# A change to a kernel

A Trainium2 kernel in Tile. Each change is traced through the code before it is run; then its result is given, and at the end why.

## The inputs

From the reference program:

~~~python
D_MODEL = 1024
BATCH = 1
SEQ = 512
DEPTH = 2
N_A_LAYERS = DEPTH // 2
N_B_LAYERS = DEPTH - N_A_LAYERS
D_FF = 256 * ((8 * D_MODEL // 3 + 255) // 256)
CONV_WIDTH = 3
HEAD_DIM = 64
N_HEADS = D_MODEL // (2 * HEAD_DIM)
Q_BLOCK = 128
EPS = 1e-6
LAMBDA_STD = 0.1
kernel_name = "yoco_shortconv_diffattn_macaron"
_drawn_inputs = setup_inputs
def setup_inputs(seed: int = 0) -> dict:
    key = jax.random.key(seed)
    ks = jax.random.split(key, 20)
    f32 = jnp.float32
    nrm = lambda k, shape, fan_in: jax.random.normal(k, shape, f32) * (fan_in ** -0.5)
    return {
        "x": jax.random.normal(ks[0], (BATCH, SEQ, D_MODEL), f32),
        "g_norm": 1.0 + 0.02 * jax.random.normal(ks[1], (DEPTH, 6, D_MODEL), f32),
        "w_ffn_gate": nrm(ks[2], (DEPTH, 2, D_MODEL, D_FF), D_MODEL),
        "w_ffn_up": nrm(ks[3], (DEPTH, 2, D_MODEL, D_FF), D_MODEL),
        "w_ffn_down": nrm(ks[4], (DEPTH, 2, D_FF, D_MODEL), D_FF),
        "w_conv_in": nrm(ks[5], (N_A_LAYERS, D_MODEL, 3 * D_MODEL), D_MODEL),
        "w_conv": nrm(ks[6], (N_A_LAYERS, CONV_WIDTH, D_MODEL), CONV_WIDTH),
        "w_conv_out": nrm(ks[7], (N_A_LAYERS, D_MODEL, D_MODEL), D_MODEL),
        "g_kv": 1.0 + 0.02 * jax.random.normal(ks[8], (D_MODEL,), f32),
        "w_kv": nrm(ks[9], (D_MODEL, 2 * D_MODEL), D_MODEL),
        "w_q": nrm(ks[10], (N_B_LAYERS, D_MODEL, D_MODEL), D_MODEL),
        "lambda_q1": LAMBDA_STD * jax.random.normal(ks[11], (N_B_LAYERS, HEAD_DIM), f32),
        "lambda_k1": LAMBDA_STD * jax.random.normal(ks[12], (N_B_LAYERS, HEAD_DIM), f32),
        "lambda_q2": LAMBDA_STD * jax.random.normal(ks[13], (N_B_LAYERS, HEAD_DIM), f32),
        "lambda_k2": LAMBDA_STD * jax.random.normal(ks[14], (N_B_LAYERS, HEAD_DIM), f32),
        "g_subln": 1.0 + 0.02 * jax.random.normal(ks[15], (N_B_LAYERS, 2 * HEAD_DIM), f32),
        "w_o": nrm(ks[16], (N_B_LAYERS, D_MODEL, D_MODEL), D_MODEL),
    }
def setup_inputs(seed=0):
    import zlib
    import numpy as np
    out = dict(_drawn_inputs(seed))
    spreads = {}
    factors = {'g_kv': 3.571, 'lambda_k2': 2.741, 'g_subln': 5.225}
    for name, (base, spread) in spreads.items():
        noise = np.random.default_rng([zlib.crc32(name.encode()), seed]).standard_normal(out[name].shape)
        drawn = base * np.exp(spread * noise) if base else spread * noise
        out[name] = __import__('jax').numpy.asarray(drawn.astype(out[name].dtype))
    for name, factor in factors.items():
        out[name] = (out[name] * factor).astype(out[name].dtype)
    return out
~~~

## The kernel

This version passes the check below.

~~~python
import math
from contextlib import ExitStack
import concourse.bass as bass
import concourse.tile as tile
from concourse import mybir
from concourse.masks import make_identity
from concourse._compat import with_exitstack
F32 = mybir.dt.float32
F32R = mybir.dt.float32r
BF16 = mybir.dt.bfloat16
AF = mybir.ActivationFunctionType
ALU = mybir.AluOpType
AX = mybir.AxisListType
PSUM = bass.MemoryType.PSUM
P = 128
D = 1024
S = 512
FF = 2816
NK = D // P
NF = FF // P
NH = 8
HD = 64
EPS = 1e-6
CHUNKS = [(0, 7), (7, 14), (14, 22)]
HALVES = [(0, 256), (256, 512)]
FULL = (0, 512)
HEAD_PAIRS = 3
TAIL = 4
POST_FIRST = 4
WUNITS = 7
TEMPS = 4
HALF_TEMPS = 10
RAW = 2
LAMBDA_INIT = 0.8 - 0.6 * math.exp(-0.3 * 1)
MASKED = -3.0e38
@with_exitstack
def yoco_kernel(ctx: ExitStack, tc, i, out):
    nc = tc.nc
    const = ctx.enter_context(tc.tile_pool(name="const", bufs=1))
    xpool = ctx.enter_context(tc.tile_pool(name="xpool", bufs=1))
    apool = ctx.enter_context(tc.tile_pool(name="apool", bufs=5 * NK))
    mpool = ctx.enter_context(tc.tile_pool(name="mpool", bufs=1))
    wraw = ctx.enter_context(tc.tile_pool(name="wraw", bufs=RAW))
    wsp = ctx.enter_context(tc.tile_pool(name="wsp", bufs=WUNITS))
    tpool = ctx.enter_context(tc.tile_pool(name="tpool", bufs=1))
    small = ctx.enter_context(tc.tile_pool(name="small", bufs=4))
    rpool = ctx.enter_context(tc.tile_pool(name="rpool", bufs=1))
    def slot(dtype, name):
        return apool.tile([P, S], dtype, tag="a", name=name)
    def parts_of(name):
        return slot(F32R, name + "_hi"), slot(F32R, name + "_lo")
    def large(dtype, name):
        return mpool.tile([P, 4, 2 + S], dtype, tag="l", name=name, bufs=2)
    def temp(n=S, name="t"):
        if n <= S // 2:
            return tpool.tile([P, S // 2], F32, tag="th", name=name, bufs=HALF_TEMPS)[:, :n]
        return tpool.tile([P, S], F32, tag="t", name=name, bufs=TEMPS)[:, :n]
    ps = ctx.enter_context(tc.tile_pool(name="ps", bufs=6, space=PSUM))
    pst = ctx.enter_context(tc.tile_pool(name="pst", bufs=2, space=PSUM))
    nc.scalar.preload_act_table_set("abs_reciprocal_sqrt_and_small")
    halves = {}
    for n in (D, 2 * HD):
        halves[n] = const.tile([P, P], F32, name=f"half{n}")
        nc.vector.memset(halves[n], -0.5 / n)
    eps = const.tile([P, 1], F32, name="eps")
    nc.vector.memset(eps, EPS)
    gn = const.tile([P, 12, NK], F32, name="gn")
    nc.scalar.dma_start(gn, i["gn"])
    gkv = const.tile([P, NK], F32, name="gkv")
    nc.scalar.dma_start(gkv, i["gkv"])
    wcv = const.tile([P, NK, 3], F32, name="wcv")
    nc.scalar.dma_start(wcv, i["wcv"])
    gsub = const.tile([P, 1], F32, name="gsub")
    nc.scalar.dma_start(gsub, i["gsub"])
    x = xpool.tile([P, NK, S], F32, name="x")
    for k in range(0, NK, 2):
        nc.sync.dma_start(x[:, k : k + 2, :256], i["x"][:, k : k + 2, :256])
    half_g = const.tile([P, 12, NK], F32, name="half_g")
    nc.vector.tensor_scalar_mul(half_g, gn, 0.5)
    def pair_of_units(name):
        hi = wsp.tile([P, 1024], F32R, tag="whi", name=name + "hi")
        lo = wsp.tile([P, 1024], F32R, tag="wlo", name=name + "lo")
        return hi, lo
    def unit(src, n):
        raw = wraw.tile([P, 1024], F32, tag="raw", name="raw")
        nc.sync.dma_start(raw[:, :n], src)
        hi, lo = pair_of_units("w")
        nc.scalar.copy(hi[:, :n], raw[:, :n])
        nc.vector.tensor_tensor(lo[:, :n], raw[:, :n], hi.bitcast(F32)[:, :n], op=ALU.subtract)
        return hi, lo
    def split(dst_hi, dst_lo, src, on_act=True):
        if on_act:
            nc.scalar.copy(dst_hi, src)
        else:
            nc.vector.tensor_copy(dst_hi, src)
        nc.vector.tensor_tensor(dst_lo, src, dst_hi.bitcast(F32), op=ALU.subtract)
    def products(acc, pairs, first=True, last=True):
        n = len(pairs)
        for j, (wh, wl, ah, al) in enumerate(pairs):
            nc.tensor.matmul(acc, wh, ah, start=first and j == 0, stop=False)
            nc.tensor.matmul(acc, wh, al, start=False, stop=False)
            nc.tensor.matmul(acc, wl, ah, start=False, stop=last and j == n - 1)
    def cols(u, k):
        return u[0][:, k * P : (k + 1) * P], u[1][:, k * P : (k + 1) * P]
    def sums(us, t):
        return [ps.tile([P, S], F32, tag="ps", name="acc")[:, : t[1] - t[0]] for _ in us]
    def projects(us, h, t, accs=None, ks=None, nk=None):
        accs = accs or sums(us, t)
        for k in ks or range(len(h)):
            hh, hl = h[k]
            for u, acc in zip(us, accs):
                pair = cols(u, k) + (hh[:, t[0] : t[1]], hl[:, t[0] : t[1]])
                products(acc, [pair], k == 0, k == (nk or len(h)) - 1)
        return accs
    def project(u, h, t):
        return projects([u], h, t)[0]
    def inv_rms(total, dst, n, by_log=False):
        y = temp(n, "n_y")
        if by_log:
            nc.scalar.activation(y, total, AF.Ln, bias=eps, scale=-2.0)
            nc.scalar.activation(y, y, AF.Exp, scale=-0.5)
        else:
            nc.scalar.activation(y, total, AF.Abs_reciprocal_sqrt, bias=eps, scale=-2.0)
        q = temp(n, "n_q")
        nc.scalar.square(q, y)
        nc.vector.scalar_tensor_tensor(q, total, -0.5 * EPS, q, op0=ALU.add, op1=ALU.mult)
        nc.vector.scalar_tensor_tensor(dst, q, 1.5, y, op0=ALU.add, op1=ALU.mult)
    def squares_of(accs, src, m):
        acc = accs[m % 2]
        if m < 2:
            nc.scalar.square(acc, src)
        else:
            sq = temp(src.shape[-1], "sq")
            nc.scalar.square(sq, src)
            nc.vector.tensor_tensor(acc, acc, sq, op=ALU.add)
    def total_of(accs, n):
        tot = pst.tile([P, S], F32, tag="st", name="tot")[:, :n]
        for j, acc in enumerate(accs):
            nc.tensor.matmul(tot, halves[D], acc, start=j == 0, stop=j == 1)
        return tot
    def new_h():
        return [parts_of("h") for _ in range(NK)]
    class Prenorm:
        def __init__(self, gi):
            self.gi, self.h = gi, new_h()
            self.r2 = rpool.tile([P, S], F32, tag="r2", name="r2")
        def hi(self, k, t):
            a, b = t
            nc.scalar.mul(self.h[k][0][:, a:b], x[:, k, a:b], gn[:, self.gi, k : k + 1])
        def lo(self, k, t):
            a, b = t
            hh, hl = self.h[k]
            nc.vector.scalar_tensor_tensor(
                hl[:, a:b],
                x[:, k, a:b],
                gn[:, self.gi, k : k + 1],
                hh.bitcast(F32)[:, a:b],
                op0=ALU.mult,
                op1=ALU.subtract,
            )
        def rest(self, t):
            a, b = t
            accs = [rpool.tile([P, S // 2], F32, tag=z, name=z) for z in ("xacc0", "xacc1")]
            for k in range(NK):
                squares_of(accs, x[:, k, a:b], k)
            inv_rms(total_of(accs, b - a), self.r2[:, a:b], b - a)
    class Store:
        def hi(self, k, t):
            a, b = t
            nc.sync.dma_start(out[:, k, a:b], x[:, k, a:b])
        def lo(self, k, t):
            pass
        def rest(self, t):
            pass
    def post(f, r1, c, t, after, ks=range(NK)):
        a, b = t
        for k in ks:
            d = temp(b - a, "d")
            nc.vector.scalar_tensor_tensor(d, f[k][:, a:b], c[:, k : k + 1], r1, op0=ALU.mult, op1=ALU.mult)
            nc.vector.tensor_tensor(x[:, k, a:b], x[:, k, a:b], d, op=ALU.add)
            after.hi(k, t)
            if k > 0:
                after.lo(k - 1, t)
        if k == NK - 1:
            after.lo(k, t)
    def run(steps):
        for _ in steps:
            pass
    def closing(groups, c, after, then, step=2):
        f = [slot(F32, "f") if p is None else p for p in groups.parts]
        faccs = [rpool.tile([P, S], F32, tag=z, name=z) for z in ("facc0", "facc1")]
        def finish(ms, t):
            a, b = t
            for m, acc in zip(ms, groups(ms, t)):
                if groups.parts[m] is None:
                    nc.scalar.copy(f[m][:, a:b], acc)
                else:
                    nc.vector.tensor_tensor(f[m][:, a:b], f[m][:, a:b], acc, op=ALU.add)
                squares_of([z[:, a:b] for z in faccs], f[m][:, a:b], m)
        def rms(t):
            a, b = t
            for m in range(NK - TAIL, NK):
                finish([m], t)
            r1 = temp(b - a, "r1")
            inv_rms(total_of([z[:, a:b] for z in faccs], b - a), r1, b - a)
            return r1
        for m in range(0, NK - TAIL, step):
            finish(range(m, m + step), FULL)
        one, two = HALVES
        post(f, rms(one), c, one, after)
        r1 = rms(two)
        ahead = then(one)
        next(ahead, None)
        after.rest(one)
        post(f, r1, c, two, after, range(POST_FIRST))
        next(ahead, None)
        post(f, r1, c, two, after, range(POST_FIRST, NK))
        run(ahead)
        after.rest(two)
        run(then(two))
    class Groups:
        def __init__(self, load, a, parts=None):
            self.load, self.a, self.units, self.begun = load, a, {}, ()
            self.parts = parts or [None] * NK
        def __call__(self, ms, t):
            for m in ms:
                if m not in self.units:
                    self.units[m] = self.load(m)
            us = [self.units[m] for m in ms]
            if self.begun and list(ms) == [0]:
                return projects(us, self.a, t, *self.begun)
            return projects(us, self.a, t)
        def begin(self, ks):
            if not self.begun:
                self.units[0] = self.load(0)
                self.begun = sums([0], FULL), None
            projects([self.units[0]], self.a, FULL, self.begun[0], ks, NK)
            self.begun = self.begun[0], range(ks[-1] + 1, NK)
    def ffn(l, s, h, pn, extra=None):
        r2 = pn.r2
        parts = [None] * NK
        load = lambda m: (unit(i["wg"][l, s, m], 1024), unit(i["wu"][l, s, m], 1024))
        us, act = [], []
        def gate(accs, t, a):
            p, q = t
            n = q - p
            g, up = accs
            gs = temp(n, "gs")
            nc.vector.tensor_tensor(gs, g, r2[:, p:q], op=ALU.mult)
            us = temp(n, "us")
            nc.vector.tensor_tensor(us, up, r2[:, p:q], op=ALU.mult)
            nc.scalar.activation(gs, gs, AF.Silu)
            nc.vector.tensor_tensor(us, us, gs, op=ALU.mult)
            split(a[0][:, p:q], a[1][:, p:q], us)
        def start():
            us.extend(load(m) for m in range(HEAD_PAIRS))
            act.extend(parts_of("act") for _ in range(HEAD_PAIRS))
        def head(t, first=False):
            if not us:
                start()
            if first:
                accs = [project(u, h, t) for m in range(2) for u in us[m]]
            else:
                accs = projects([*us[0], *us[1]], h, t)
            yield
            gate(accs[:2], t, act[0])
            gate(accs[2:], t, act[1])
            yield
            for m in range(2, HEAD_PAIRS):
                gate(projects(us[m], h, t), t, act[m])
        def body(after, then):
            for ci, (m0, m1) in enumerate(CHUNKS):
                a = act if ci == 0 else []
                for m in range(m0 + len(a), m1):
                    a.append(parts_of("act"))
                    gate(projects(load(m), h, FULL), FULL, a[-1])
                n = m1 - m0
                down = Groups(lambda m: unit(i["wd"][l, s, m][:, m0 * P : m1 * P], n * P), a, parts)
                if ci == 0 and extra is not None:
                    extra()
                if ci == len(CHUNKS) - 1:
                    closing(down, half_g[:, 6 * l + (1 if s == 0 else 5), :], after, then)
                    continue
                for m in range(NK):
                    (acc,) = down([m], FULL)
                    if parts[m] is None:
                        parts[m] = slot(F32, "f")
                        nc.scalar.copy(parts[m], acc)
                    else:
                        nc.vector.tensor_tensor(parts[m], parts[m], acc, op=ALU.add)
        head.start = start
        return head, body
    def conv(l, h, pn):
        r2 = pn.r2
        rr = rpool.tile([P, S], F32, tag="rr", name="rr")
        y, us, cus = [], [], []
        load = lambda m: [unit(i["wci"][j * NK + m], 1024) for j in (1, 2, 0)]
        def tile_of(m, t, accs):
            p, q = t
            n = q - p
            c, u, b = accs
            cs = temp(n, "cs")
            nc.scalar.copy(cs, c)
            if m == 0:
                nc.scalar.square(rr[:, p:q], r2[:, p:q])
            if p == 0:
                if m % 4 == 0:
                    z = large(F32, "cu")
                    nc.vector.memset(z[:, :, 0:2], 0.0)
                    cus.extend(z[:, k, :] for k in range(4))
                y.append(parts_of("y"))
            cu = cus[m]
            v = cu[:, 2 + p : 2 + q]
            nc.vector.tensor_tensor(v, u, cs, op=ALU.mult)
            nc.vector.tensor_tensor(v, v, rr[:, p:q], op=ALU.mult)
            z = temp(n, "z")
            nc.scalar.mul(z, v, wcv[:, m, 2:3])
            nc.vector.scalar_tensor_tensor(z, cu[:, 1 + p : 1 + q], wcv[:, m, 1:2], z, op0=ALU.mult, op1=ALU.add)
            nc.vector.scalar_tensor_tensor(z, cu[:, p:q], wcv[:, m, 0:1], z, op0=ALU.mult, op1=ALU.add)
            nc.vector.tensor_tensor(z, z, b, op=ALU.mult)
            nc.vector.tensor_tensor(z, z, r2[:, p:q], op=ALU.mult)
            split(y[m][0][:, p:q], y[m][1][:, p:q], z)
        def head(t):
            if t[0] == 0:
                us.extend(load(m) for m in range(2))
            accs = projects(us[0], h, t)
            yield
            tile_of(0, t, accs)
            yield
            tile_of(1, t, projects(us[1], h, t))
        def body(after, then):
            for m in range(2, NK):
                tile_of(m, FULL, projects(load(m), h, FULL))
            closing(Groups(lambda m: unit(i["wco"][m], 1024), y), gn[:, 6 * l + 3, :], after, then)
        return head, body
    def attention(l, h, pn, xkv):
        c = const
        ident = c.tile([P, P], F32, name="ident")
        make_identity(nc, ident)
        ident16 = c.tile([P, P], BF16, name="ident16")
        nc.vector.tensor_copy(ident16, ident)
        mask = c.tile([P, P], BF16, name="mask")
        nc.gpsimd.memset(mask, 0.0)
        nc.gpsimd.affine_select(
            out=mask, in_=mask, compare_op=ALU.is_ge, fill=MASKED, base=0, pattern=[[-1, P]], channel_multiplier=1
        )
        gs = c.tile([P, 1], F32, name="gs")
        nc.vector.tensor_scalar_mul(gs, gsub, 1.0 - LAMBDA_INIT)
        lam = temp(4 * HD, "lam")
        nc.scalar.dma_start(lam, i["lam"].broadcast_to([P, 4 * HD]))
        lprod = temp(2 * HD, "lprod")
        nc.vector.tensor_tensor(lprod, lam[:, : 2 * HD], lam[:, 2 * HD :], op=ALU.mult)
        lsum = c.tile([P, 2], F32, name="lsum")
        nc.vector.reduce_sum(lsum, lprod.rearrange("p (n d) -> p n d", d=HD), axis=AX.X)
        lexp = c.tile([P, 2], F32, name="lexp")
        nlam = c.tile([P, 1], F32, name="nlam")
        NB = S // P
        r2 = pn.r2
        us, qs = [], []
        def query(n, t, acc):
            a, b = t
            nc.vector.tensor_tensor(qs[n][:, a:b], acc, r2[:, a:b], op=ALU.mult)
        def head(t):
            if t[0] == 0:
                us.extend(unit(i["wq"][n], 1024) for n in range(4))
                qs.extend(slot(F32, "q") for _ in range(NH))
            accs = projects(us, h, t)
            yield
            for n, acc in enumerate(accs):
                query(n, t, acc)
        def body(after, then):
            table = tc.keep_in_program_order(nc.scalar.preload_act_table_set("natural_log_exp_and_others"))
            with tc.issue_after(table.ins):
                nc.scalar.activation(lexp, lsum, AF.Exp)
            nc.vector.tensor_tensor(nlam, lexp[:, 1:2], lexp[:, 0:1], op=ALU.subtract)
            nc.vector.tensor_scalar_add(nlam, nlam, -LAMBDA_INIT)
            hkv = new_h()
            for n in range(len(us), NH):
                query(n, FULL, project(unit(i["wq"][n], 1024), h, FULL))
                if n < NH - 1:
                    for k in range(3 * (n - 4), min(3 * (n - 3), NK)):
                        split(hkv[k][0], hkv[k][1], xkv[k])
            v = {}
            def values(half):
                accs = [ps.tile([P, S], F32, tag="ps", name="v_acc") for _ in range(NB)]
                for kk in range(NK // 2):
                    uh, ul = unit(i["wv"][half][:, kk * 1024 : (kk + 1) * 1024], 1024)
                    for j in range(2):
                        k = 2 * kk + j
                        for tt in range(NB):
                            ah, al = (z[:, tt * P : (tt + 1) * P] for z in hkv[k])
                            wh, wl = (z[:, j * S : (j + 1) * S] for z in (uh, ul))
                            nc.tensor.matmul(accs[tt], ah, wh, start=k == 0, stop=False)
                            nc.tensor.matmul(accs[tt], al, wh, start=False, stop=False)
                            nc.tensor.matmul(accs[tt], ah, wl, start=False, stop=k == NK - 1)
                for tt in range(NB):
                    v[half, tt] = parts_of("v")
                    split(*v[half, tt], accs[tt])
            kacc, ku, kq, aT, mixed, pv = {}, {}, {}, {}, {}, {}
            def keys(n, k0, k1):
                if k0 == 0:
                    kacc[n] = ps.tile([P, S], F32, tag="ps", name="k_acc")
                    ku[n] = unit(i["wk"][n], 1024)
                for k in range(k0, k1):
                    products(kacc[n], [cols(ku[n], k) + tuple(hkv[k])], k == 0, k == NK - 1)
                if k1 == NK:
                    split(kq[n][2], kq[n][3], kacc[n])
            def queries(n):
                hi, lo = pair_of_units("kq")
                kq[n] = [hi[:, :S], lo[:, :S], hi[:, S:], lo[:, S:]]
                split(kq[n][0], kq[n][1], qs[n])
            def scores(n, *qts):
                qh, ql, kh, kl = kq[n]
                nq = len(qts)
                top = small.tile([P, 2, nq], F32, tag="top", name="top")
                sc = []
                banks = [ps.tile([P, S], F32, tag="ps", name="sc") for _ in range(2)]
                at = 0
                for z, qt in enumerate(qts):
                    w = (qt + 1) * P
                    qq = slice(qt * P, w)
                    sc.append([bank[:, at : at + w] for bank in banks])
                    at += w
                    for j, (q, k) in enumerate(((qh, kh), (qh, kl), (ql, kh))):
                        for cc, s in enumerate(sc[z]):
                            r = slice(cc * HD, (cc + 1) * HD)
                            nc.tensor.matmul(s, q[r, qq], k[r, :w], start=j == 0, stop=False)
                    for cc, s in enumerate(sc[z]):
                        nc.tensor.matmul(s[:, qt * P :], ident16, mask, start=False, stop=True)
                        nc.vector.tensor_reduce(top[:, cc, z : z + 1], s, axis=AX.X, op=ALU.max)
                neg = small.tile([P, 2, nq], F32, tag="neg", name="neg")
                nc.vector.tensor_scalar_mul(neg, top, -(HD**-0.5))
                sums = small.tile([P, 2, nq], F32, tag="sums", name="sums")
                inv = small.tile([P, 2, nq], F32, tag="inv", name="inv")
                pe = {}
                for z, qt in enumerate(qts):
                    for cc in range(2):
                        pe[cc, z] = temp((qt + 1) * P, "e")
                        nc.scalar.activation(
                            pe[cc, z],
                            sc[z][cc],
                            AF.Exp,
                            bias=neg[:, cc, z : z + 1],
                            scale=HD**-0.5,
                            accum_out=sums[:, cc, z : z + 1],
                        )
                nc.vector.reciprocal(inv, sums)
                nl = small.tile([P, nq], F32, tag="nl", name="nl")
                nc.vector.tensor_scalar_mul(nl, inv[:, 1, :], nlam)
                for z, qt in enumerate(qts):
                    p, m = pe[0, z], pe[1, z]
                    nc.scalar.mul(m, m, nl[:, z : z + 1])
                    nc.vector.scalar_tensor_tensor(p, p, inv[:, 0, z : z + 1], m, op0=ALU.mult, op1=ALU.add)
                    mixed[n, qt] = p
            def block(z, j, qt):
                return z[:, (3 * j + qt) * P : (3 * j + NB) * P]
            def turn(n, qt):
                if qt == NB - 1:
                    aT[n] = [large(F32R, z).rearrange("p a b -> p (a b)")[:, : 13 * P] for z in ("aT_hi", "aT_lo")]
                tr = pst.tile([P, NB, P], F32, tag="st", name="tr")
                for j in range(qt + 1):
                    nc.tensor.transpose(tr[:, j, :], mixed[n, qt][:, j * P : (j + 1) * P], ident)
                dst = [z.rearrange("p (j s) -> p j s", s=P)[:, qt : 4 * qt + 1 : 3, :] for z in aT[n]]
                split(*dst, tr[:, : qt + 1, :])
            def attend(n):
                oacc = ps.tile([P, S], F32, tag="ps", name="oacc")
                e0 = (n % 4) * P
                for j in range(NB):
                    vh, vl = (z[:, e0 : e0 + P] for z in v[n // 4, j])
                    ah, al = (block(z, j, j) for z in aT[n])
                    q = slice(j * P, S)
                    nc.tensor.matmul(oacc[:, q], vh, ah, start=j == 0, stop=False)
                    nc.tensor.matmul(oacc[:, q], vh, al, start=False, stop=False)
                    nc.tensor.matmul(oacc[:, q], vl, ah, start=False, stop=j == NB - 1)
                nc.scalar.copy(qs[n], oacc)
                pv[n] = temp(S, "osq")
                nc.scalar.square(pv[n], qs[n])
            def sub_norm(n):
                tot = pst.tile([P, S], F32, tag="st", name="otot")
                nc.tensor.matmul(tot, halves[2 * HD], pv[n], start=True, stop=True)
                ro = temp(S, "ro")
                inv_rms(tot, ro, S, by_log=True)
                nc.vector.scalar_tensor_tensor(qs[n], qs[n], gs, ro, op0=ALU.mult, op1=ALU.mult)
            on = []
            wo = Groups(lambda m: unit(i["wo"][m], 1024), on)
            def normed(*ns):
                for n in ns:
                    on.append(parts_of("on"))
                    split(*on[n], qs[n])
            values(0)
            queries(0)
            keys(0, 0, NK)
            values(1)
            scores(0, 3)
            for n in range(NH):
                more = n < NH - 1
                scores(n, 2)
                if more:
                    queries(n + 1)
                    keys(n + 1, 0, 4)
                else:
                    normed(4, 5)
                    wo.begin(range(0, 4))
                if n > 0:
                    attend(n - 1)
                turn(n, 3)
                if more:
                    keys(n + 1, 4, NK)
                else:
                    wo.begin(range(4, 6))
                scores(n, 1, 0)
                if n > 0:
                    sub_norm(n - 1)
                if n == 5:
                    normed(0, 1, 2, 3)
                turn(n, 2)
                if more:
                    scores(n + 1, 3)
                turn(n, 1)
                turn(n, 0)
            normed(6)
            attend(NH - 1)
            sub_norm(NH - 1)
            normed(7)
            closing(wo, gn[:, 6 * l + 3, :], after, then, step=1)
        return head, body
    xkv = []
    def keep():
        for _ in range(2):
            z = large(F32, "xkv")
            xkv.extend(z[:, k, :S] for k in range(4))
        for k in range(NK):
            nc.vector.scalar_tensor_tensor(xkv[k], x[:, k, :], gkv[:, k : k + 1], pn.r2, op0=ALU.mult, op1=ALU.mult)
    subs = [
        lambda p: ffn(0, 0, p.h, p),
        lambda p: conv(0, p.h, p),
        lambda p: ffn(0, 1, p.h, p),
        lambda p: ffn(1, 0, p.h, p, keep),
        lambda p: attention(1, p.h, p, xkv),
        lambda p: ffn(1, 1, p.h, p),
    ]
    pn = Prenorm(0)
    head, body = subs[0](pn)
    head.start()
    for k in range(0, NK, 4):
        nc.sync.dma_start(x[:, k : k + 4, 256:], i["x"][:, k : k + 4, 256:])
    for t in HALVES:
        for k in range(NK):
            pn.hi(k, t)
            pn.lo(k, t)
        pn.rest(t)
        run(head(t, t[0] == 0))
    for j in range(1, len(subs)):
        nxt = Prenorm(2 * j)
        head, next_body = subs[j](nxt)
        body(nxt, head)
        body, pn = next_body, nxt
    body(Store(), lambda t: iter(()))
def _tiles(w):
    k, m = w.shape
    return w.reshape(k // P, P, m // P, P).transpose(2, 1, 0, 3).reshape(m // P, P, k)
def _cols(v):
    import numpy as np
    return np.moveaxis(v.reshape(*v.shape[:-1], NK, P), -1, 0)
def kernel(**inputs):
    import numpy as np
    import concourse.bacc as bacc
    from concourse.bass_utils import run_bass_kernel_spmd
    a = {k: np.asarray(v) for k, v in inputs.items()}
    stack = lambda w: np.stack([np.stack([_tiles(z) for z in y]) for y in w])
    w_kv = a["w_kv"]
    arrays = {
        "x": a["x"].reshape(S, NK, P).transpose(2, 1, 0),
        "gn": _cols(a["g_norm"].reshape(12, D)),
        "gkv": _cols(a["g_kv"]),
        "wg": stack(a["w_ffn_gate"]),
        "wu": stack(a["w_ffn_up"]),
        "wd": stack(a["w_ffn_down"]),
        "wci": _tiles(a["w_conv_in"][0]),
        "wcv": np.moveaxis(_cols(a["w_conv"][0]), 1, 2),
        "wco": _tiles(a["w_conv_out"][0]),
        "wk": _tiles(w_kv[:, :D]),
        "wv": w_kv[:, D:].reshape(NK, P, 2, S).transpose(2, 1, 0, 3).reshape(2, P, NK * S),
        "wq": _tiles(a["w_q"][0]),
        "wo": _tiles(a["w_o"][0]),
        "lam": np.stack([a[n][0] for n in ("lambda_q1", "lambda_q2", "lambda_k1", "lambda_k2")]).reshape(1, 4 * HD),
        "gsub": a["g_subln"].reshape(P, 1),
    }
    arrays = {f"in_{k}": np.ascontiguousarray(v) for k, v in arrays.items()}
    nc = bacc.Bacc("TRN2", target_bir_lowering=False, num_devices=1)
    aps = {
        k[3:]: nc.dram_tensor(k, v.shape, mybir.dt.from_np(v.dtype), kind="ExternalInput").ap()
        for k, v in arrays.items()
    }
    out = nc.dram_tensor("out_x", (P, NK, S), F32, kind="ExternalOutput").ap()
    with tile.TileContext(nc) as tc:
        yoco_kernel(tc, aps, out)
    r = run_bass_kernel_spmd(nc, [arrays], core_ids=[0])
    y = np.asarray(r.results[0]["out_x"])
    return np.ascontiguousarray(y.transpose(2, 1, 0)).reshape(1, S, D)
~~~

## The check

Each version is built for the chip and then run in the instruction-level simulator with its race detector on. The run must end, and the outputs must be finite and agree with the reference within bounds. A version can fail by a data race, a semaphore race, a deadlock, NaN or inf, wrong values, a read of memory that it has not written, or a refusal by the build. The simulator fills memory that was never written with NaN and refuses most reads of bytes that still belong to an earlier tile. Tile gives a tile its slot at its first write; tiles of one tag take their slots in the order in which the code first writes them, while other ready work may be reordered; a deadlock over slots is found when the kernel is built.

## Change 1, to the kernel above

~~~diff
--- before.py
+++ after.py
@@ -22,6 +22,7 @@
 HD = 64
 EPS = 1e-6
 CHUNKS = [(0, 7), (7, 14), (14, 22)]
+LAST_CHUNKS = [(0, 8), (8, 16), (16, 22)]
 HALVES = [(0, 256), (256, 512)]
 FULL = (0, 512)
 HEAD_PAIRS = 3
@@ -73,20 +74,24 @@
     gsub = const.tile([P, 1], F32, name="gsub")
     nc.scalar.dma_start(gsub, i["gsub"])
     x = xpool.tile([P, NK, S], F32, name="x")
-    for k in range(0, NK, 2):
-        nc.sync.dma_start(x[:, k : k + 2, :256], i["x"][:, k : k + 2, :256])
+    def load_x(k, n, t):
+        nc.sync.dma_start(x[:, k : k + n, t[0] : t[1]], i["x"][:, k : k + n, t[0] : t[1]])
     half_g = const.tile([P, 12, NK], F32, name="half_g")
     nc.vector.tensor_scalar_mul(half_g, gn, 0.5)
     def pair_of_units(name):
         hi = wsp.tile([P, 1024], F32R, tag="whi", name=name + "hi")
         lo = wsp.tile([P, 1024], F32R, tag="wlo", name=name + "lo")
         return hi, lo
-    def unit(src, n):
+    def unit(src, n, pieces=1, between=lambda: None):
         raw = wraw.tile([P, 1024], F32, tag="raw", name="raw")
-        nc.sync.dma_start(raw[:, :n], src)
         hi, lo = pair_of_units("w")
-        nc.scalar.copy(hi[:, :n], raw[:, :n])
-        nc.vector.tensor_tensor(lo[:, :n], raw[:, :n], hi.bitcast(F32)[:, :n], op=ALU.subtract)
+        for j in range(pieces):
+            if j > 0:
+                between()
+            z = slice(j * n // pieces, (j + 1) * n // pieces)
+            nc.sync.dma_start(raw[:, z], src[:, z])
+            nc.scalar.copy(hi[:, z], raw[:, z])
+            nc.vector.tensor_tensor(lo[:, z], raw[:, z], hi.bitcast(F32)[:, z], op=ALU.subtract)
         return hi, lo
     def split(dst_hi, dst_lo, src, on_act=True):
         if on_act:
@@ -164,14 +169,6 @@
             for k in range(NK):
                 squares_of(accs, x[:, k, a:b], k)
             inv_rms(total_of(accs, b - a), self.r2[:, a:b], b - a)
-    class Store:
-        def hi(self, k, t):
-            a, b = t
-            nc.sync.dma_start(out[:, k, a:b], x[:, k, a:b])
-        def lo(self, k, t):
-            pass
-        def rest(self, t):
-            pass
     def post(f, r1, c, t, after, ks=range(NK)):
         a, b = t
         for k in ks:
@@ -183,6 +180,7 @@
                 after.lo(k - 1, t)
         if k == NK - 1:
             after.lo(k, t)
+    idents = []
     def run(steps):
         for _ in steps:
             pass
@@ -220,26 +218,92 @@
         run(then(two))
     class Groups:
         def __init__(self, load, a, parts=None):
-            self.load, self.a, self.units, self.begun = load, a, {}, ()
+            self.load, self.a, self.units, self.begun = load, a, {}, {}
             self.parts = parts or [None] * NK
+        def take(self, m):
+            if m not in self.units:
+                self.units[m] = self.load(m)
+            return self.units[m]
         def __call__(self, ms, t):
-            for m in ms:
-                if m not in self.units:
-                    self.units[m] = self.load(m)
-            us = [self.units[m] for m in ms]
-            if self.begun and list(ms) == [0]:
-                return projects(us, self.a, t, *self.begun)
+            us = [self.take(m) for m in ms]
+            if ms[0] in self.begun and t == FULL:
+                return projects(us, self.a, t, *self.begun[ms[0]])
             return projects(us, self.a, t)
-        def begin(self, ks):
-            if not self.begun:
-                self.units[0] = self.load(0)
-                self.begun = sums([0], FULL), None
-            projects([self.units[0]], self.a, FULL, self.begun[0], ks, NK)
-            self.begun = self.begun[0], range(ks[-1] + 1, NK)
+        def begin(self, m, ks):
+            accs = self.begun[m][0] if m in self.begun else sums([m], FULL)
+            projects([self.take(m)], self.a, FULL, accs, ks, NK)
+            self.begun[m] = accs, range(ks[-1] + 1, NK)
+    class ByTokens:
+        def __init__(self, src, gi):
+            self.src = src
+            self.f = {}
+            self.g = [slot(F32, "g") for _ in range(2)]
+            for z, half in enumerate(self.g):
+                nc.scalar.dma_start(half, i["gtok"][:, z * S : (z + 1) * S].broadcast_to([P, S]))
+                nc.vector.tensor_scalar_mul(half, half, 0.5)
+            self.x = {}
+            for z in range(2):
+                both = large(F32, "xt").rearrange("p a b -> p (a b)")
+                for j in range(4):
+                    self.x[2 * z + j // 2, j % 2] = both[:, j * S : (j + 1) * S]
+        def turn(self, tt):
+            for half in range(2):
+                tr = pst.tile([P, S], F32, tag="st", name="xtr")
+                for j in range(4):
+                    nc.tensor.transpose(
+                        tr[:, j * P : (j + 1) * P], x[:, 4 * half + j, tt * P : (tt + 1) * P], idents[0]
+                    )
+                nc.scalar.copy(self.x[tt, half], tr)
+        def __call__(self, m0, m1, a, last):
+            us = {}
+            order = [(tt, half) for half in range(2) for tt in range(S // P)]
+            for tt, half in sorted(order) if last else order:
+                if half not in us:
+                    us[half] = [
+                        unit(self.src[half][:, m * S : (m + 2) * S], 2 * S) for m in range(m0, m1, 2)
+                    ]
+                acc = ps.tile([P, S], F32, tag="ps", name="d_acc")
+                for k in range(m1 - m0):
+                    ah, al = (z[:, tt * P : (tt + 1) * P] for z in a[k])
+                    wh, wl = (z[:, k % 2 * S : (k % 2 + 1) * S] for z in us[half][k // 2])
+                    nc.tensor.matmul(acc, ah, wh, start=k == 0, stop=False)
+                    nc.tensor.matmul(acc, al, wh, start=False, stop=False)
+                    nc.tensor.matmul(acc, ah, wl, start=False, stop=k == m1 - m0 - 1)
+                if m0 == 0:
+                    self.f[tt, half] = slot(F32, "f")
+                    nc.scalar.copy(self.f[tt, half], acc)
+                else:
+                    f = self.f[tt, half]
+                    nc.vector.tensor_tensor(f, f, acc, op=ALU.add)
+                if last:
+                    self.finish(tt, half)
+        def finish(self, tt, half):
+            f = self.f[tt, half]
+            if half == 0:
+                self.sums = small.tile([P, 2], F32, tag="top", name="fsum")
+            sq = slot(F32, "sq")
+            nc.scalar.activation(sq, f, AF.Square, accum_out=self.sums[:, half : half + 1])
+            nc.vector.tensor_tensor(self.scaled(tt, half), f, self.g[half], op=ALU.mult)
+            if half == 0:
+                return
+            tot = small.tile([P, 1], F32, tag="nl", name="ftot")
+            nc.vector.tensor_scalar(
+                tot, self.sums[:, 0:1], self.sums[:, 1:2], -0.5 / D, op0=ALU.add, op1=ALU.mult
+            )
+            r = small.tile([P, 1], F32, tag="nl", name="fr")
+            inv_rms(tot, r, 1)
+            for z in range(2):
+                y = self.scaled(tt, z)
+                nc.vector.scalar_tensor_tensor(y, y, r, self.x[tt, z], op0=ALU.mult, op1=ALU.add)
+                nc.sync.dma_start(out[tt][:, z * S : (z + 1) * S], y)
+        def scaled(self, tt, half):
+            if (tt, half, "s") not in self.f:
+                self.f[tt, half, "s"] = slot(F32, "fg")
+            return self.f[tt, half, "s"]
     def ffn(l, s, h, pn, extra=None):
         r2 = pn.r2
         parts = [None] * NK
-        load = lambda m: (unit(i["wg"][l, s, m], 1024), unit(i["wu"][l, s, m], 1024))
+        load = lambda m, *cut: (unit(i["wg"][l, s, m], 1024, *cut), unit(i["wu"][l, s, m], 1024))
         us, act = [], []
         def gate(accs, t, a):
             p, q = t
@@ -252,8 +316,8 @@
             nc.scalar.activation(gs, gs, AF.Silu)
             nc.vector.tensor_tensor(us, us, gs, op=ALU.mult)
             split(a[0][:, p:q], a[1][:, p:q], us)
-        def start():
-            us.extend(load(m) for m in range(HEAD_PAIRS))
+        def start(*cut):
+            us.extend(load(m, *(cut if m == 0 else ())) for m in range(HEAD_PAIRS))
             act.extend(parts_of("act") for _ in range(HEAD_PAIRS))
         def head(t, first=False):
             if not us:
@@ -268,14 +332,23 @@
             yield
             for m in range(2, HEAD_PAIRS):
                 gate(projects(us[m], h, t), t, act[m])
-        def body(after, then):
-            for ci, (m0, m1) in enumerate(CHUNKS):
+        def body(after=None, then=None):
+            chunks = CHUNKS if then else LAST_CHUNKS
+            if not then:
+                by_tokens = ByTokens(i["wdt"], 11)
+            for ci, (m0, m1) in enumerate(chunks):
                 a = act if ci == 0 else []
                 for m in range(m0 + len(a), m1):
                     a.append(parts_of("act"))
                     gate(projects(load(m), h, FULL), FULL, a[-1])
+                if not then:
+                    by_tokens(m0, m1, a, ci == len(chunks) - 1)
+                    if ci == 0:
+                        for tt in range(S // P):
+                            by_tokens.turn(tt)
+                    continue
                 n = m1 - m0
-                down = Groups(lambda m: unit(i["wd"][l, s, m][:, m0 * P : m1 * P], n * P), a, parts)
+                down = Groups(lambda m: unit(i["wd"][2 * l + s, m][:, m0 * P : m1 * P], n * P), a, parts)
                 if ci == 0 and extra is not None:
                     extra()
                 if ci == len(CHUNKS) - 1:
@@ -337,6 +410,7 @@
         c = const
         ident = c.tile([P, P], F32, name="ident")
         make_identity(nc, ident)
+        idents.append(ident)
         ident16 = c.tile([P, P], BF16, name="ident16")
         nc.vector.tensor_copy(ident16, ident)
         mask = c.tile([P, P], BF16, name="mask")
@@ -494,25 +568,27 @@
             scores(0, 3)
             for n in range(NH):
                 more = n < NH - 1
-                scores(n, 2)
                 if more:
                     queries(n + 1)
                     keys(n + 1, 0, 4)
-                else:
+                scores(n, 2)
+                if not more:
                     normed(4, 5)
-                    wo.begin(range(0, 4))
+                    wo.begin(0, range(0, 4))
                 if n > 0:
                     attend(n - 1)
                 turn(n, 3)
                 if more:
                     keys(n + 1, 4, NK)
                 else:
-                    wo.begin(range(4, 6))
+                    wo.begin(0, range(4, 6))
                 scores(n, 1, 0)
                 if n > 0:
                     sub_norm(n - 1)
                 if n == 5:
                     normed(0, 1, 2, 3)
+                if not more:
+                    wo.begin(1, range(0, 6)); wo.begin(2, range(0, 6))
                 turn(n, 2)
                 if more:
                     scores(n + 1, 3)
@@ -541,21 +617,28 @@
     ]
     pn = Prenorm(0)
     head, body = subs[0](pn)
-    head.start()
-    for k in range(0, NK, 4):
-        nc.sync.dma_start(x[:, k : k + 4, 256:], i["x"][:, k : k + 4, 256:])
-    for t in HALVES:
-        for k in range(NK):
-            pn.hi(k, t)
-            pn.lo(k, t)
-        pn.rest(t)
-        run(head(t, t[0] == 0))
+    one, two = HALVES
+    def first(k, n, t):
+        load_x(k, n, t)
+        for j in range(k, k + n):
+            pn.hi(j, t)
+            pn.lo(j, t)
+    first(0, 2, one)
+    head.start(2, lambda: (first(2, 2, one), first(4, 2, one), first(6, 2, one)))
+    ahead = head(one, True)
+    next(ahead)
+    pn.rest(one)
+    first(0, 4, two)
+    first(4, 4, two)
+    run(ahead)
+    pn.rest(two)
+    run(head(two))
     for j in range(1, len(subs)):
         nxt = Prenorm(2 * j)
         head, next_body = subs[j](nxt)
         body(nxt, head)
         body, pn = next_body, nxt
-    body(Store(), lambda t: iter(()))
+    body()
 def _tiles(w):
     k, m = w.shape
     return w.reshape(k // P, P, m // P, P).transpose(2, 1, 0, 3).reshape(m // P, P, k)
@@ -575,7 +658,7 @@
         "gkv": _cols(a["g_kv"]),
         "wg": stack(a["w_ffn_gate"]),
         "wu": stack(a["w_ffn_up"]),
-        "wd": stack(a["w_ffn_down"]),
+        "wd": stack(a["w_ffn_down"].reshape(1, 4, FF, D)[:, :3])[0],
         "wci": _tiles(a["w_conv_in"][0]),
         "wcv": np.moveaxis(_cols(a["w_conv"][0]), 1, 2),
         "wco": _tiles(a["w_conv_out"][0]),
@@ -583,6 +666,8 @@
         "wv": w_kv[:, D:].reshape(NK, P, 2, S).transpose(2, 1, 0, 3).reshape(2, P, NK * S),
         "wq": _tiles(a["w_q"][0]),
         "wo": _tiles(a["w_o"][0]),
+        "wdt": a["w_ffn_down"][1, 1].reshape(NF, P, 2, S).transpose(2, 1, 0, 3).reshape(2, P, NF * S),
+        "gtok": a["g_norm"].reshape(12, D)[11:],
         "lam": np.stack([a[n][0] for n in ("lambda_q1", "lambda_q2", "lambda_k1", "lambda_k2")]).reshape(1, 4 * HD),
         "gsub": a["g_subln"].reshape(P, 1),
     }
@@ -592,9 +677,9 @@
         k[3:]: nc.dram_tensor(k, v.shape, mybir.dt.from_np(v.dtype), kind="ExternalInput").ap()
         for k, v in arrays.items()
     }
-    out = nc.dram_tensor("out_x", (P, NK, S), F32, kind="ExternalOutput").ap()
+    out = nc.dram_tensor("out_x", (S // P, P, D), F32, kind="ExternalOutput").ap()
     with tile.TileContext(nc) as tc:
         yoco_kernel(tc, aps, out)
     r = run_bass_kernel_spmd(nc, [arrays], core_ids=[0])
     y = np.asarray(r.results[0]["out_x"])
-    return np.ascontiguousarray(y.transpose(2, 1, 0)).reshape(1, S, D)
+    return y.reshape(1, S, D)
~~~

### Trace

1. The diff, in order.
- `LAST_CHUNKS` is new: widths 8, 8 and 6.
- The x loads move into `load_x`. `unit` gains `pieces` and `between`, cutting raw, whi and wlo into column slices.
- `Store` goes and `idents` is added.
- `Groups` keys `begun` by m, so several `ps` banks can be held.
- `ByTokens` is new: two `g` slots, eight `f`, `sq` and `fg` in tag `a`; two tiles in tag `l`; `st` banks; `top` and `nl` small tiles.
- `ffn.start` takes `*cut` and `ffn.body` branches on `then`; `wd` is indexed by `2 * l + s`.
- In attention, `scores(n, 2)` moves after `keys(n + 1, 0, 4)`, and wo groups 1 and 2 are begun early.
- The opening is reordered. The host adds `wdt` and `gtok`, and the output becomes token-major.

2. Opening. Does every x read follow its load? `first(0, 2, one)` loads x 0-1 and then calls `hi` and `lo` on them. The `between` call loads k=2..7 inside the first weight unit, between its two 512-column pieces. Then `next(ahead)` projects all eight h over 0:256. `pn.rest(one)` writes r2 0:256 before the `gate` calls in `run(ahead)`, and `pn.rest(two)` precedes `run(head(two))`. Each piece of `unit` writes raw, hi and lo on the same slice z, [0,512) then [512,1024), so the unit is fully written. Six units live of 7. This closes.

3. Attention PSUM. At n=7, `wo.begin(0, range(0, 4))` takes one of 6 `ps` banks, attend(6) one and scores(7,1,0) two. After them groups 1 and 2 take one each, with no dependence on anything later freeing them: the score banks end in the Exp reads and attend's in its copy. Then attend(7) needs one more: 3 held plus 1 is 4. For n<7, one kacc, two score banks and one oacc, with the preceding two score banks, total 6. No cycle here.
Operands: on[0..5] exist by `normed(0, 1, 2, 3)` at n=5 and `normed(4, 5)` at n=7. In `closing` with step=1 and t FULL, m=0, 1, 2 take `begun[m]` with range(6, 8), so k=7 closes with stop. Units held: kq[7] and three wo, 4 of 7.

4. Host layouts. `w_ffn_down` (2,2,FF,D) reshaped to (1,4,FF,D) and cut to 3 gives indices 0, 1, 2 = 2l+s for the three feature-major ffns. `wdt[half][p, m*512 + c]` is row m*128+p, column half*512+c. `self.src[half][:, m * S : (m + 2) * S]` is 1024 columns, and all chunk widths are even. The output tile tt has tokens on partitions, matching `y.reshape(1, S, D)`. `gtok` is row 11, and `half * 0.5` matches half_g. Layouts agree.

5. `ByTokens` operands. Product: lhsT `ah` [128 ff, 128 tokens], rhs `wh` [128, 512], one 2 KiB bank. Transposes are float32 into PSUM with `idents[0]`, written in attention. `self.x` takes two `l` tiles of 2056 floats, four 512-column blocks each, filled by `turn` before `finish` reads them. Sums are two columns, both written before `tot`. Legal.

6. Weight units in `ByTokens.__call__`. For a chunk of 8, each half has 4 units. The order is half-major, so half 0's four are finished before half 1's exceed 7. In the last chunk the order is tt-major with 3+3=6 units live. This fits.

7. Slots of tag `a`: `bufs=5 * NK` = 40, and the diff does not change it. Does the last ffn fit? Live sets:
- h: `new_h()` gives 8 pairs = 16. Every `projects(load(m), h, FULL)` reads all of h, up to m=21, so all 16 live until the third chunk's gates.
- g: 2, written in `ByTokens.__init__` by DMA and scaling, read only in `finish` in the last chunk.
- f: 8, one per (tt, half), from chunk 0, accumulated into until the end.
- act: 2 per ff tile.

8. Chunk 0 (m 0..7): h 16 + g 2 + act 16 = 34. f then takes slots 35 to 40 for its first six copies. The seventh copy needs a freed slot. The act tiles are last read by the eighth group's matmuls. That group needs a bank: the first six copies free theirs, so groups 7 and 8 run without the seventh copy. The act slots come free and f 7 and 8 get theirs. The sum of 42 resolves here, as f is written after the matmuls.

9. Chunk 1 (m 8..15): chunk 0's act tiles are gone. Held before it: h 16 + g 2 + f 8 = 26, leaving 14. `a.append(parts_of("act"))` for m=8..14 takes 7 pairs = 14, total 40. For m=15, `split(a[0]...)` first writes a hi tile: slot 41, with a lo as 42.

10. Can any of the 40 come free before m=15's split?
- f: read and rewritten by `nc.vector.tensor_tensor(f, f, acc, op=ALU.add)` of chunk 1 and of chunk 2. Not free.
- g: needed in `finish`, in chunk 2.
- act 8..14: each is read by all eight (tt, half) groups. Could early matmuls for k=0..6 release one? All eight groups would need a bank, but each opened group waits for k=7, which is m=15's act, and `ps` has 6. The eighth group cannot open, so no act tile is released.
- h: could the gates of m=16..21 run ahead? Their twelve accumulators need `ps` banks. Draining them needs `t` temps, of which there are 4, two held per unfinished gate, with m=15's gate holding two while its split waits. m=16's holds the other two. Six banks cover m=17..19, and m=20 and 21 cannot finish reading h. Their act tiles also come after m=15 in first-write order of tag `a`. So h stays.

11. The cycle: m=15's split waits for a slot; every slot waits for readers that follow m=15's act. Check against the earlier constants: CHUNKS has middle width 7, so 16 + 8 + 14 = 38, and its last width 8 gives 16 + 8 + 16 = 40 exactly. The new middle width 8 with two extra g tiles gives 42. The count is consistent with 40 having been sized to the full.

12. Remaining: chunk 2 would hold f 8, g 2, act 12, plus sq and up to 8 fg, under 40 once h is gone. `temp(1)` in `inv_rms` gives a [P,1] slice, and `total` in SBUF is legal for ScalarE and VectorE. No earlier fault appears.

13. Forecast: the single finding is the slot cycle in tag `a` in the last ffn's second chunk, certain on every schedule and met when the kernel is built, before any value is computed. A deadlock is expected.

Verdict before the run: it deadlocks (chance of passing: 4 in 100).

### Result

The version deadlocked.

~~~text
DeadlockException: Deadlock detected!
Tile act_hi_14612 (needed by I-14682, InstTensorCopy from kernel.py::98) is waiting for a slot of tag 'a' of pool 'apool' (bufs=40); all of that tag's slots are held by act_hi_14108, act_hi_14180, act_hi_14252, act_hi_14324, act_hi_14396, act_hi_14468, act_hi_14540, act_lo_14109, act_lo_14181, act_lo_14253, act_lo_14325, act_lo_14397, act_lo_14469, act_lo_14541, f_13845, f_13872, f_13899, f_13926, f_13977, f_14004, f_14031, f_14058, g_13428, g_13429, h_hi_10525, h_hi_10527, h_hi_10529, h_hi_10531, h_hi_10533, h_hi_10535, h_hi_10537, h_hi_10539, h_lo_10526, h_lo_10528, h_lo_10530, h_lo_10532, h [cut]
Tile whi_15015 (needed by I-15018, InstTensorCopy from kernel.py::93) is waiting for a slot of tag 'whi' (without tag= or offset=, a tile's tag is its name) of pool 'wsp' (bufs=7); all of that tag's slots are held by whi_14703, whi_14813, whi_14819, whi_14825, whi_14831, whi_14943, whi_14949.
Tile raw_15086 (needed by I-15089, InstDMACopy from kernel.py::92) is waiting for a slot of tag 'raw' (without tag= or offset=, a tile's tag is its name) of pool 'wraw' (bufs=2); all of that tag's slots are held by raw_15014, raw_15020.
Tile d_acc_14888 (needed by I-14889, InstMatmult from kernel.py::269) is waiting for a slot of tag 'ps' of pool 'ps' (bufs=6); all of that tag's slots are held by d_acc_14708, d_acc_14734, d_acc_14760, d_acc_14786, d_acc_14836, d_acc_14862.
If the tiles on a line above must be live at the same time, raise bufs= for their tag or give some of them another tag.
  line 681, in kernel: with tile.TileContext(nc) as tc:
~~~

## Trying a fix

Step 10 found this: `act_hi_14612` is m=15's, and tag 'a' (bufs=40) holds fourteen act, eight f, both g, and h (list cut). The `g` writes in `ByTokens.__init__` set it off. Deferring them to their only reader, the last chunk, leaves 16 + 8 + 16 = 40.

~~~diff
--- before.py
+++ after.py
@@ -238,8 +238,4 @@
             self.src = src
             self.f = {}
-            self.g = [slot(F32, "g") for _ in range(2)]
-            for z, half in enumerate(self.g):
-                nc.scalar.dma_start(half, i["gtok"][:, z * S : (z + 1) * S].broadcast_to([P, S]))
-                nc.vector.tensor_scalar_mul(half, half, 0.5)
             self.x = {}
             for z in range(2):
@@ -257,4 +253,9 @@
         def __call__(self, m0, m1, a, last):
             us = {}
+            if last:
+                self.g = [slot(F32, "g") for _ in range(2)]
+                for z, g in enumerate(self.g):
+                    nc.scalar.dma_start(g, i["gtok"][:, z * S : (z + 1) * S].broadcast_to([P, S]))
+                    nc.vector.tensor_scalar_mul(g, g, 0.5)
             order = [(tt, half) for half in range(2) for tt in range(S // P)]
             for tt, half in sorted(order) if last else order:
~~~

Chunk 1 now needs exactly 40 slots, so m=15's pair fits and its eight groups can release their act tiles. In chunk 2, h 16, f 8, act 12 and g 2 make 38; h is then free before the `sq` and `fg` tiles. Six weight units still fit in seven. The risk is the zero margin in chunk 1 and a fault in `finish` that the deadlock hid. Chance of passing: 87 in 100.

The patched version passed the check.

The pass confirms that moving the `g` writes removes the deadlock and that no second fault lay behind it for this check; the patched version was not run on a chip. The patch cures the fault and keeps the whole change. It gives up loading and scaling `g` under the first two chunks. Raising `bufs=5 * NK` by two would also hold all 42 tiles, but it takes 4 KiB more per partition. The SBUF pools as declared already add up to about 207.7 KiB of the roughly 208 KiB that the Trainium skill's page on SBUF gives as usable, so by that count there is no room; no run tested it.

## Why change 1 failed

The rule is from the code and the message: tiles of one tag that must live together have to fit its `bufs`, and a tile takes its slot at its first write, whenever it is read. Before the change, the last ffn put no `g` tiles in tag `a`, and the narrower middle chunk of `CHUNKS` left slots over.

On a chip. The build stops while the instructions are being ordered, so no program exists and nothing reaches a chip.

The trace in hindsight. The forecast of a deadlock was right, and for the right cause: steps 7, 9, 10 and 11 decide it.

Step 10 has two false details. "m=16's holds the other two. Six banks cover m=17..19" is wrong: the message shows all six `ps` slots held by `d_acc` tiles, and later gates' accumulators come after them in that tag, so no gate from m=16 on starts. "m=15's gate holding two" should be one: `gs` is last read by the multiply into `us`. The conclusion that h stays is unaffected.

The pass of the patched version bears out steps 2 to 6 and 12 in their conclusions, as far as the check reaches.

To carry over. When a change adds tiles to a tag or makes more of them live together, sum the live tiles stage by stage from each tile's first write to its last read or write. Where the sum passes `bufs`, ask whether a held slot can come free without the write that waits: in chunk 0 one can, in chunk 1 none can. A tile written at set-up but read only in the last chunk counts in every chunk between.
